# A change to a kernel

A Trainium2 kernel in Tile. Each change is traced through the code before it is run; then its result is given, and at the end why.

## The inputs

From the reference program:

~~~python
D_MODEL = 1024
BATCH = 1
SEQ = 512
DEPTH = 1
D_MIX = 2 * D_MODEL
D_ML = D_MIX // 2
N_ML_HEADS = 4
ML_HEAD_DIM = D_ML // N_ML_HEADS
QK_CONV = 4
ML_CHUNK = 128
D_CV = D_MIX - D_ML
CV_KERNEL = 31
N_IN = 2 * D_ML + D_ML + D_ML + 2 * N_ML_HEADS + 2 * D_CV
D_FF = ((8 * D_MODEL // 3 + 127) // 128) * 128
FFN_KERNEL = 3
N_MOD = 6
EPS = 1e-6
DEPTH_2 = 2
CHUNK = 64
Q_BLOCK = 128
N_MIXERS = 2
FOX_HEADS = 16
FOX_HEAD_DIM = D_MODEL // FOX_HEADS
HGRN_EXPAND = 128
HGRN_HEADS = D_MODEL // HGRN_EXPAND
HGRN_HEAD_DIM = HGRN_EXPAND
D_FF_2 = -(-8 * D_MODEL // (3 * 256)) * 256
N_FOX = (DEPTH_2 + 1) // 2
N_HGRN = DEPTH_2 // 2
_drawn_inputs = setup_inputs
def setup_inputs(seed=0):
    out = dict(first_inputs(seed))
    for name, value in second_inputs(seed + 1).items():
        if name != "x":
            out[name + "_2"] = value
    return out
def setup_inputs(seed=0):
    import zlib
    import numpy as np
    out = dict(_drawn_inputs(seed))
    spreads = {}
    factors = {'qk_conv_b': 8.0,
     'igate_b': 200.0,
     'cv_ln_b': 4.023,
     'ffn_conv_b': 3.252,
     'hgrn_gnorm_2': 133.042}
    for name, (base, spread) in spreads.items():
        noise = np.random.default_rng([zlib.crc32(name.encode()), seed]).standard_normal(out[name].shape)
        drawn = base * np.exp(spread * noise) if base else spread * noise
        out[name] = __import__('jax').numpy.asarray(drawn.astype(out[name].dtype))
    for name, factor in factors.items():
        out[name] = (out[name] * factor).astype(out[name].dtype)
    return out
~~~

## The kernel

This version passes the check below. Parts that the changes do not touch are left out, as marked.

~~~python
from contextlib import contextmanager
import numpy as np
import concourse.bass as bass
import concourse.tile as tile
from concourse import mybir
from concourse.masks import make_identity
F32 = mybir.dt.float32
F32R = mybir.dt.float32r
U8 = mybir.dt.uint8
AF = mybir.ActivationFunctionType
ALU = mybir.AluOpType
PSUM = bass.MemoryType.PSUM
T = 512
HALVES = (slice(0, 256), slice(256, 512))
# ... lines 15 to 20 left out
FOXH = 16
# ... lines 22 to 25 left out
    ("qk_conv_w", 64), ("qk_conv_b", 16), ("cv_dw_w", 248), ("ffn_conv_w", 132),
    ("ffn_conv_b", 44), ("norm_gains", 64), ("lb", 24), ("gnorm", 1), ("gate_b", 1), ("fox_b", 1),
]
PCOL = {}
_o = 0
for _n, _w in _PCOLS:
    PCOL[_n] = (_o, _w)
    _o += _w
NP_ = _o
def cols(v):
    v = np.asarray(v)
    v = v.reshape(-1, v.shape[-1] // 128, 128)
    return np.ascontiguousarray(v.transpose(2, 0, 1)).reshape(128, -1)
def units(w, starts):
    kb = w.shape[0] // 128
    u = np.stack([w[:, s:s + 128].reshape(kb, 128, 128).transpose(1, 0, 2) for s in starts])
    return np.ascontiguousarray(u).reshape(len(starts), 128, kb * 128)
def units_tok(w, start):
    u = []
    for g in range(4):
# ... lines 46 to 51 stand in the diff
    g = {k: np.asarray(v) for k, v in inp.items()}
    out = {}
    out["xT"] = np.ascontiguousarray(g["x"][0].reshape(T, KB, 128).transpose(2, 1, 0)).reshape(128, KB * T)
    P = np.zeros((128, NP_), np.float32)
    def put(name, a):
        o, w = PCOL[name]
        P[:a.shape[0], o:o + w] = a
    put("c", cols(g["c"]))
    put("ada_b", cols(g["ada_b"]))
    for n in ("mix_pre_g", "mix_post_g", "ffn_pre_g", "ffn_post_g", "ml_norm_g", "cv_dw_b", "cv_ln_g",
              "cv_ln_b", "qk_conv_b", "ffn_conv_b"):
        put(n, cols(g[n]))
    for n in ("qk_conv_w", "cv_dw_w", "ffn_conv_w"):
        put(n, cols(g[n][0]))
    put("norm_gains", cols(g["norm_gains_2"]))
    put("lb", cols(g["hgrn_lb_table_2"]))
    put("gnorm", cols(g["hgrn_gnorm_2"]))
    put("gate_b", np.concatenate([g["igate_b"][0], g["fgate_b"][0]])[:, None])
    put("fox_b", g["fox_b_f_2"][0][:, None])
    out["par"] = P
    a = g["ada_w"][0].reshape(KB, 128, 6, 8, 128)
    out["ada0"] = np.ascontiguousarray(a[:, :, 0:2].transpose(3, 1, 0, 2, 4)).reshape(8, 128, 2048)
    out["ada1"] = np.ascontiguousarray(a[:, :, 2:].reshape(KB, 128, 8, 512).transpose(2, 1, 0, 3)).reshape(8, 128, 4096)
    w = g["w_in"][0]
# ... lines 76 to 82 stand in the diff
    out["woh"] = units(w[:1024], seq(0, 8))
    out["woy"] = units(w[1024:], seq(0, 8))
    def ffn(tag, up, down, first, second):
        out["up" + tag] = units(up, [s for j in range(FFB) for s in (first + 128 * j, second + 128 * j)])
        for i, (c0, n) in enumerate(CHUNKS):
            out["dn%s%d" % (tag, i)] = units(down[c0 * 128:(c0 + n) * 128], seq(0, 8))
    ffn("a", g["ffn_up"][0], g["ffn_down"][0], FFB * 128, 0)
    for i, tag in enumerate("bc"):
# ... lines 91 to 102 stand in the diff
class Weights:
    def __init__(self, k, names):
        self.k = k
        self.src = [(n, u) for n, order in names for u in order]
        self.raw = []
        self.done = self.taken = 0
        self.ready = []
    def load(self, upto):
        k = self.k
        while len(self.raw) < min(upto, len(self.src)):
            n, u = self.src[len(self.raw)]
            ap = k.A[n]
            t = k.wp.tile([128, 1024], F32, name="w", tag="w", bufs=k.bufs["w"])[:, 0:ap.shape[2]]
            k.nc.sync.dma_start(t, ap[u])
            self.raw.append(t)
    def split(self, upto):
        k, nc = self.k, self.k.nc
        while self.done < min(upto, len(self.src)):
            self.load(self.done + 1)
            raw = self.raw[self.done]
            size = raw.shape[1]
            wh = k.wp.tile([128, 1024], F32R, name="wh", tag="wh", bufs=k.bufs["wh"])[:, 0:size]
            nc.scalar.copy(wh, raw)
            wl = k.wp.tile([128, 1024], F32R, name="wl", tag="wl", bufs=k.bufs["wl"])[:, 0:size]
            k.V.tensor_sub(wl, raw, wh.bitcast(F32))
            self.ready.append((wh, wl))
# ... lines 129 to 140 left out
    def take(self, n=128, ahead=2, load=True):
        self.split(self.taken + 1 + ahead)
        if load:
            self.load(self.taken + 1 + self.k.load_ahead)
        self.taken += 1
        v = lambda t: t.rearrange("p (k n) -> p k n", n=n)
        wh, wl = self.ready.pop(0)
        return v(wh), v(wl)
# ... lines 149 to 153 left out
class Out:
# ... lines 155 to 157 left out
    def square(self, m, hf):
        k = self.k
        c = slice(0, T) if hf is None else HALVES[hf]
# ... lines 161 to 163 left out
class Norm:
    def __init__(self, k, g, gn, name=None):
        self.k, self.g, self.gn, self.name = k, g, gn, name
        self.U, self.rb, self.n, self.done = [], {}, [0, 0], set()
        self.ss, self.last, self.box = None, {}, {"r": {}}
    def chain(self, out, hf):
# ... lines 170 to 175 left out
        while self.n[hf] < KB:
            yield
            self.upto(self.n[hf] + 1, hf)
    def upto(self, n, hf):
        while self.n[hf] < min(n, KB):
# ... lines 181 to 184 left out
    def block(self, j, hf):
# ... lines 186 to 191 left out
        nc.scalar.activation(hi, x, AF.Copy, scale=s)
        k.V.scalar_tensor_tensor(lo, x, s, hi.bitcast(F32), op0=ALU.mult, op1=ALU.subtract)
# ... lines 194 to 196 left out
    def pre(self, hf):
# ... lines 198 to 203 left out
        k.nc.scalar.copy(self.box["rb"][:, c], k.bcast(r))
        self.done.add(hf)
    def get(self, kb, hf):
        k = self.k
        while hf not in self.rb:
            k.slot()
        self.upto(kb + 2, hf)
        return self.U[kb]
    def finish(self):
        while len(self.done) < 2:
            self.k.slot()
        if self.name:
            self.k.dump(self.name, self.k.X)
class ModNorm:
# ... lines 218 to 220 left out
        self.U, self.rb, self.n, self.ss = [], {}, [0, 0], None
    def chain(self, out, hf):
# ... lines 223 to 238 left out
        for _ in range(3):
# ... lines 240 to 243 left out
        k.nc.scalar.copy(rb, k.bcast(r))
        self.rb[hf] = rb
    def get(self, kb, hf):
        k, c = self.k, HALVES[hf]
        while hf not in self.rb:
            k.slot()
        while self.n[hf] < min(kb + 2, KB):
# ... lines 251 to 279 left out
class Kernel:
    def __init__(self, tc, A, out, dump=None, stop=None):
        self.tc, self.nc, self.A, self.out = tc, tc.nc, A, out
        self.dump_fn, self.stop = dump, stop
        self.V, self.PE = self.nc.vector, self.nc.tensor
# ... lines 285 to 291 left out
    def blk(self, tag, dt=F32, shape=None):
        return self.bp.tile(shape or [128, T], dt, name=tag, tag=tag, bufs=self.bufs[tag])
    def tmp(self, dt=F32, shape=None):
        return self.blk("t", dt, shape)
    def mm(self, shape=None):
        return self.pp.tile(shape or [128, T], F32, name="mm", tag="mm", bufs=4)
    def ax(self, shape=None):
        return self.pp.tile(shape or [128, T], F32, name="ax", tag="ax", bufs=4)
    def small(self, shape, dt=F32, tag="sm", bufs=6):
        return self.sp.tile(shape, dt, name=tag, tag=tag, bufs=bufs)
    def const(self, shape, name, dt=F32):
        return self.cp.tile(shape, dt, name=name, tag=name)
    def p(self, name, i=0, n=1):
        o, _ = PCOL[name]
        return self.par[:, o + i:o + i + n]
    def post(self, fn, lag=1):
        self.posts.append([lag, fn])
    def slot(self):
        for e in self.posts:
            e[0] -= 1
        while self.posts and self.posts[0][0] < 0:
            self.posts.pop(0)[1]()
        while self.waiting and len(self.sides) < self.maxside:
            self.sides.append(self.waiting.pop(0))
        self.credit += self.rate
        while self.credit >= 1.0:
            self.credit -= 1.0
            for g in list(self.sides):
                if next(g, self) is self:
                    self.sides.remove(g)
            while self.waiting and len(self.sides) < self.maxside:
                self.sides.append(self.waiting.pop(0))
    def fill(self, gen, late=1000000):
        p = self.tc.cur_priority
        self.tc.cur_priority = p + late
        for _ in gen:
            pass
        self.tc.cur_priority = p
    def side(self, gen):
        self.waiting.append(gen)
    def flush_posts(self):
        while self.posts:
            self.posts.pop(0)[1]()
    def drain(self):
        while self.sides or self.waiting:
            self.credit = 0.0
            self.slot()
        self.flush_posts()
    def mm3(self, ps, lhs, rhs, start, stop):
        (lh, ll), (rh, rl) = lhs, rhs
        mm = self.PE.matmul
        mm(ps, lh, rh, start=start, stop=False)
        mm(ps, lh, rl, start=False, stop=False)
        mm(ps, ll, rh, start=False, stop=stop)
    def unit(self, U, evac, lag=1):
        wh, wl = self.W.take()
        ps = self.mm()
        kb = wh.shape[1]
        for k in range(kb):
            self.mm3(ps, (wh[:, k], wl[:, k]), U[k], k == 0, k == kb - 1)
            if k in (2, 5) or k == kb - 1:
                if k == kb - 1:
                    self.post(lambda: evac(ps), lag)
                self.slot()
    def unit_tok(self, U, evac, lag=1, ax=0):
        ws = [self.W.take(256), self.W.take(256)]
        mm = self.PE.matmul
        for tb in range(4):
            ts = slice(tb * 128, (tb + 1) * 128)
            ps = (self.ax if tb < ax else self.mm)([128, 256])
            for k in range(KB):
                wh, wl = ws[k // 4]
                lh, ll = U[k][0][:, ts], U[k][1][:, ts]
                mm(ps, lh, wh[:, k % 4], start=k == 0, stop=False)
                mm(ps, lh, wl[:, k % 4], start=False, stop=False)
                mm(ps, ll, wh[:, k % 4], start=False, stop=k == 7)
# ... lines 368 to 373 stand in the diff
        pss = [self.mm() for _ in range(n)]
        for k in range(kb):
            U = get(k)
            for (wh, wl), ps in zip(ws, pss):
                self.mm3(ps, (wh[:, k], wl[:, k]), U, k == 0, k == kb - 1)
            if k == kb - 1:
                for ps, ev in zip(pss, evacs):
                    self.post(lambda ps=ps, ev=ev: ev(ps), 0)
            self.slot()
    def group_halves(self, norm, evacs, extra=None, tag="Q"):
        n = len(evacs)
        ws = [self.W.take(ahead=(5 if n == 4 else 3) if i == 0 else 0, load=i == 0) for i in range(4)]
        ws += [self.W.take_blocks(tag) for _ in range(4, n)]
        pss = [self.mm() if i < 4 else self.ax() for i in range(n)]
        for hf, c in enumerate(HALVES):
            if hf == 0:
                key = lambda q: (q[0] + 2 * (q[1] == n - 1), q[1])
            else:
                key = lambda q: q if q[0] < 5 else (5 + q[1], q[0])
            seen = -1
            for e, (k, i) in enumerate(sorted(((k, i) for k in range(KB) for i in range(n)), key=key)):
                U = norm.get(k, hf)
# ... lines 396 to 399 left out
                self.mm3(pss[i][:, c], (ws[i][0][:, k], ws[i][1][:, k]), (U[0][:, c], U[1][:, c]), k == 0, k == KB - 1)
                if e % n == n - 1:
                    self.slot()
        norm.finish()
        for ps, ev in zip(pss, evacs):
            self.post(lambda ps=ps, ev=ev: ev(ps), 0)
        self.slot()
    def tail(self, F, out, evac, nxt, done=4):
        kb, n = len(F), KB - done
        ws = [self.W.take(ahead=n - 1 if i == 0 else 0, load=i == 0) for i in range(n)]
        pss = [self.mm() for _ in range(n)]
        for hf, c in enumerate(HALVES):
            for i, ((wh, wl), ps) in enumerate(zip(ws, pss)):
                for k in range(kb):
                    self.mm3(ps[:, c], (wh[:, k], wl[:, k]), (F[k][0][:, c], F[k][1][:, c]), k == 0, k == kb - 1)
                    if k == kb - 1:
                        self.post(lambda ps=ps, i=i, hf=hf: evac(done + i, ps, hf), 0 if i == n - 1 else 1)
                    if k in (kb // 2 - 1, kb - 1):
                        self.slot()
            self.sides.append(nxt.chain(out, hf))
    def tail_all(self, get, out, evac, nxt):
        ws = [self.W.take(ahead=3 if i == 0 else 0, load=i == 0) for i in range(4)]
        F = []
        for hf, c in enumerate(HALVES):
            pss = {}
            def run(i, k):
                (wh, wl), U = ws[i], F[k]
                self.mm3(pss[i][:, c], (wh[:, k], wl[:, k]), (U[0][:, c], U[1][:, c]), k == 0, k == KB - 1)
            def end(i, hf=hf):
                self.post(lambda ps=pss[i]: evac(i, ps, hf), 0 if i == KB - 1 else 1)
            todo = list(range(KB))
            if hf == 0:
                for i in range(4):
                    pss[i] = self.mm()
                for k in range(KB):
# ... lines 435 to 439 left out
                    self.slot()
                todo = todo[4:]
            for i in todo:
                if hf == 0:
                    ws.append(self.W.take_blocks("H"))
                pss[i] = self.mm()
                for k in range(KB):
# ... lines 447 to 449 left out
                    if k % 4 == 3:
                        self.slot()
            self.sides.append(nxt.chain(out, hf))
    def col_sums(self, ps, ss, more=()):
        src, n = [ss, *more], ps.shape[1]
        for i, a in enumerate(src):
            for tb in range(n):
                self.PE.matmul(ps[:, tb], a[:, tb * 128:(tb + 1) * 128], self.ones[:, 0:ps.shape[2]],
# ... lines 458 to 462 left out
    def bcast(self, r):
        n = r.shape[1]
        ps = self.ax([128, n * 128])
        for tb in range(n):
            self.PE.transpose(ps[:, tb * 128:(tb + 1) * 128], r[:, tb:tb + 1].to_broadcast([128, 128]), self.ident)
        return ps
    def rms(self, ss, n, more=()):
        tbs = ss.shape[1] // 128
        ps = self.ax([128, tbs, 128])
        self.col_sums(ps, ss, more)
        v = self.small([128, tbs], tag="v")
        self.V.tensor_scalar(v, ps[:, :, 0], 1.0 / n, EPS, op0=ALU.mult, op1=ALU.add)
# ... lines 475 to 483 left out
    def hilo(self, src, tag, tag2=None):
        nc = self.nc
        hi, lo = self.blk(tag, F32R), self.blk(tag2 or tag, F32R)
        nc.scalar.copy(hi, src)
# ... lines 488 to 513 left out
    def rows_hilo(self, src, tag):
        n = src.shape[0]
        hi, lo = self.blk(tag, F32R, [n, T]), self.blk(tag, F32R, [n, T])
        self.nc.scalar.copy(hi, src)
        self.V.tensor_sub(lo, src, hi.bitcast(F32))
        return hi, lo
    def row_bcast(self, rows, h):
        hi, lo = rows
        n = hi.shape[0]
        ps = self.ax()
        sel = self.identr[0:n, h:h + 1].to_broadcast([n, 128])
        self.PE.matmul(ps, sel, hi, start=True, stop=False)
        self.PE.matmul(ps, sel, lo, start=False, stop=True)
        return ps
    def ada_load(self, j):
        raw = [self.blk("H") for _ in range(4)]
# ... lines 530 to 532 left out
    def gemv(self, get, n):
        ps = self.ax([128, n])
        for k in range(KB):
            o = k % 4 * 32
            self.PE.matmul(ps[o:o + 32], self.cs[:, k:k + 1].to_broadcast([128, 32]), get(k), start=k < 4, stop=k >= 4)
        s = self.tmp(shape=[128, n])
        self.nc.scalar.copy(s, ps)
        return s
    def to_cols(self, s):
        n = s.shape[1] // 128
        ps = self.ax([128, n, 128])
        for i in range(n):
            self.PE.matmul(ps[:, i], s[:, i * 128:(i + 1) * 128], self.sel4.to_broadcast([128, 128]), start=i == 0, stop=i == n - 1)
        return ps
    def ada_part(self, m, i, tag, tag2):
# ... lines 548 to 553 left out
        def work():
            for k in range(KB):
# ... lines 556 to 558 left out
                else:
                    self.V.scalar_tensor_tensor(acc, src, self.cs[:, k:k + 1], acc, op0=ALU.mult, op1=ALU.add)
# ... lines 561 to 567 left out
    def start(self):
# ... lines 569 to 573 left out
        for n in (2, 3):
            self.W.load(n)
# ... lines 576 to 581 left out
        self.V.scalar_tensor_tensor(self.cs, th, 1.0, half_c, op0=ALU.add, op1=ALU.mult)
# ... lines 583 to 587 left out
        nc.scalar.copy(wgh, wgv)
        self.V.tensor_sub(wgl, wgv, wgh.bitcast(F32))
        rows, ms, U = {}, {}, []
# ... lines 591 to 593 left out
        def gain(j):
            ps = self.to_cols(rows.pop(j))
            m, gp = self.small([128, 2], tag="m0"), self.small([128, 1], tag="gp")
            self.V.tensor_tensor(m, ps[:, :, 0], self.p("ada_b", 0, 16).rearrange("p (i j) -> p i j", j=8)[:, :, j],
                                 op=ALU.add)
            self.V.scalar_tensor_tensor(gp, m[:, 1:2], 1.0, self.p("mix_pre_g", j), op0=ALU.add, op1=ALU.mult)
# ... lines 600 to 620 left out
        nc.scalar.copy(rb, self.bcast(r))
        norm(0)
        gain(0)
        ws = [self.W.take(ahead=0, load=False)]
# ... lines 625 to 628 left out
        ws.append(self.W.take(ahead=0, load=False))
        norm(2)
        gates = self.ax([8, T])
        pss = [self.mm() for _ in range(4)] + [self.ax() for _ in range(2)]
        done = [0] * 6
        for s in range(KB):
# ... lines 635 to 639 left out
            if s == 1:
                ws.append(self.W.take(ahead=0, load=False))
            elif 1 < s < 5:
                ws.append(self.W.take_blocks("G" if s == 2 else "Y"))
            if s + 3 < KB:
                if s < 3:
                    self.W.load(s + 4)
                raws.append(self.ada_load(s + 3))
            def run(part):
                for i, k in part:
                    wh, wl = ws[i]
                    self.mm3(pss[i], (wh[:, k], wl[:, k]), U[k], k == 0, k == KB - 1)
# ... lines 652 to 668 left out
        return U, gates, pss
    def first(self):
        nc = self.nc
        with self.tc.manual_schedule(engines={mybir.EngineType.DVE, mybir.EngineType.Activation}):
            U, gates, pss = self.start()
# ... lines 674 to 681 left out
        def conv(j):
# ... lines 683 to 685 left out
            for s in range(1, CVK):
                w = (30 - s) * 8 + j
                self.V.scalar_tensor_tensor(y[:, s:], G[j][:, :T - s], cvw[:, w:w + 1], y[:, s:],
                                            op0=ALU.mult, op1=ALU.add)
# ... lines 690 to 695 left out
                self.V.tensor_add(ysum[0], ysum[0], y)
        ysum = []
        mod = self.const([128, 32], "mod")
        fins = []
        def ev_a(j):
            def f(ps):
                g = self.blk("G")
                self.V.scalar_tensor_tensor(g, th_.pop(j), 1.0, ps, op0=ALU.add, op1=ALU.mult)
                G.append(g)
                self.fill(conv(j))
            return f
        for ps, ev in zip(pss, [ev_gt(0), ev_a(0), ev_gt(1), ev_a(1), ev_gt(2), ev_a(2)]):
            self.post(lambda ps=ps, ev=ev: ev(ps), 0)
        self.slot()
        self.side(self.gate_chain(gates))
        for j in range(3, 8):
            self.unit(U, ev_gt(j))
            self.unit(U, ev_a(j))
            if j in (4, 6):
# ... lines 715 to 721 stand in the diff
                w = lambda j: self.p("qk_conv_w", j * 16 + blk)
                t = self.tmp()
                nc.scalar.activation(t, ps, AF.Identity, scale=w(3), bias=self.p("qk_conv_b", blk))
                for s in range(1, 4):
                    self.V.scalar_tensor_tensor(t[:, s:], ps[:, :T - s], w(3 - s), t[:, s:], op0=ALU.mult, op1=ALU.add)
                q = self.blk("Q")
                nc.scalar.activation(q, t, AF.Silu)
                qk[h, i] = q
            return f
        def ev_o(i):
            def f(ps):
                tho[i] = self.blk("Q")
                nc.scalar.activation(tho[i], ps, AF.Tanh, scale=0.5)
# ... lines 735 to 749 stand in the diff
        X = self.X = self.load_x()
        def ev_h(n):
            def f(ps):
                mix.y[n] = self.blk("Q")
                nc.scalar.copy(mix.y[n], ps)
            return f
        def getH(k):
            while H[k] is None:
                self.slot()
            return H[k]
        yhl = []
        self.side(self.y_chain(Y, ysum[0], yhl))
        fins.append(self.ada_part(mod, 2, "U", "U"))
        self.rate = 1.5
        self.group(4, getH, [ev_h(n) for n in range(4)])
        self.rate = 1.0
        Hs = [getH(k) for k in range(KB)]
        for n in range(4, 8):
            self.unit(Hs, ev_h(n))
# ... lines 769 to 775 left out
        def ev_y(n, ps, hf):
            c = slice(0, T) if hf is None else HALVES[hf]
            self.V.tensor_add(mix.y[n][:, c], mix.y[n][:, c], ps[:, c])
            mix.square(n, hf)
        def getY(k):
            while len(yhl) <= k:
                self.slot()
# ... lines 783 to 785 left out
        def modulation():
            for _ in range(5):
# ... lines 788 to 790 left out
            for _ in range(9):
# ... lines 792 to 797 left out
            self.V.scalar_tensor_tensor(gp2, sc2, 1.0, self.p("ffn_pre_g", 0, 8), op0=ALU.add, op1=ALU.mult)
# ... lines 799 to 812 left out
    def gate_chain(self, ps):
        nc = self.nc
        g8 = self.blk("Q", shape=[8, T])
        self.V.tensor_scalar(g8, ps, self.p("gate_b")[0:8], None, op0=ALU.add)
# ... lines 817 to 825 left out
        self.PE.matmul(psA, selI, g8, start=True, stop=False)
        self.PE.matmul(psA, selF, F, start=False, stop=True)
        psF = self.ax([4, T])
        self.PE.matmul(psF, self.ident[0:8, 4:8], F, start=True, stop=True)
        yield
        Ar = self.blk("Q", shape=[4, T])
        self.V.tensor_copy(Ar, psA)
        M = self.blk("Q", shape=[4, T])
        self.V.tensor_tensor_scan(M, Ar, Ar, 0.0, op0=ALU.max, op1=ALU.max)
        mt = self.blk("Q", shape=[4, T])
        self.V.tensor_add(mt, M, psF)
        negM = self.tmp(shape=[4, T])
        self.V.tensor_scalar(negM, M, -1.0, None, op0=ALU.mult)
        self.negM = self.rows_hilo(negM, "rb")
        yield
        yield
        pc = self.ax([128, 2, 4, 4])
        for tb in range(4):
            ts = slice(tb * 128, (tb + 1) * 128)
            self.PE.matmul(pc[:, 0, tb], Ar[:, ts], self.ident[0:4, 0:4], start=True, stop=True)
            self.PE.matmul(pc[:, 1, tb], mt[:, ts], self.ident[0:4, 0:4], start=True, stop=True)
        yield
        self.acol = self.const([128, 4, 4], "acol")
        self.V.tensor_copy(self.acol, pc[:, 0])
# ... lines 850 to 856 stand in the diff
        q, k = [qk[h, 0], qk[h, 1]], [qk[h, 2], qk[h, 3]]
        self.dump("qk%d" % h, q + k)
        nb = self.row_bcast(self.negM, h)
        yield
        E = []
        for sb in range(4):
            n = T - sb * 128
            e = self.tmp()
            nc.scalar.activation(e[:, :n], nb[:, sb * 128:], AF.Exp, bias=self.acol[:, sb, h:h + 1])
            nc.gpsimd.affine_select(out=e[:, 0:128], in_=e[:, 0:128], pattern=[[1, 128]],
                                    compare_op=ALU.is_ge, fill=0.0, base=0, channel_multiplier=-1)
            E.append(e)
        def scores(sb):
            n = T - sb * 128
            s = self.ax()
            for d in range(2):
                self.PE.matmul(s[:, :n], k[d][:, sb * 128:(sb + 1) * 128], q[d][:, sb * 128:],
                               start=d == 0, stop=d == 1)
            return s
        def mul(sb, s):
            n = T - sb * 128
            self.V.scalar_tensor_tensor(E[sb][:, :n], s[:, :n], 1.0 / 16, E[sb][:, :n], op0=ALU.mult, op1=ALU.mult)
        s0 = scores(0)
        yield
        s1 = scores(1)
        mul(0, s0)
        yield
        s2, s3 = scores(2), scores(3)
        mul(1, s1)
        yield
        mul(2, s2)
        mul(3, s3)
        ds = self.tmp()
        self.V.tensor_copy(ds[:, 0:128], E[0][:, 0:128])
        self.V.tensor_add(ds[:, 128:], E[0][:, 128:], E[1][:, 0:384])
# ... lines 892 to 897 stand in the diff
            ps = self.ax()
            c0 = (h % 2) * 256 + e * 128
            for sb in range(4):
                self.PE.matmul(ps[:, sb * 128:], V[sb][h // 2][:, c0:c0 + 128], E[sb][:, :T - sb * 128],
                               start=sb == 0, stop=sb == 3)
            num.append(ps)
            if e:
                yield
                sq = self.tmp()
                nc.scalar.activation(sq, ps, AF.Square)
            else:
                yield
                nc.scalar.activation(ssq, ps, AF.Square)
        yield
        pc = self.ax([128, 8, 64])
        self.col_sums(pc[:, 0:4], ssq, [sq])
        self.col_sums(pc[:, 4:8], ds)
        yield
        d2 = self.small([128, 4], tag="d2")
        nc.scalar.activation(d2, pc[:, 4:8, 0], AF.Square)
        self.V.tensor_max(d2, d2, self.em2[:, :, h])
        self.V.tensor_scalar(d2, d2, EPS, None, op0=ALU.mult)
        v = self.small([128, 4], tag="v")
        self.V.scalar_tensor_tensor(v, pc[:, 0:4, 0], 1.0 / 256, d2, op0=ALU.mult, op1=ALU.add)
# ... lines 922 to 927 left out
        nc.scalar.copy(rbs, rb)
# ... lines 929 to 933 left out
        while 2 * h + 1 not in tho:
            yield
        for e in range(2):
            hb = h * 2 + e
            t = hn[e]
            self.V.scalar_tensor_tensor(t, tho[hb], 1.0, t, op0=ALU.add, op1=ALU.mult)
            self.dump("h%d" % hb, [t])
            H[hb] = self.hilo(t, "H")
    def y_chain(self, Y, ys, out):
        nc = self.nc
        for _ in range(3):
            yield
        mu = self.ax()
        self.PE.matmul(mu, self.ones, ys, start=True, stop=True)
        vs = self.blk("ss")
        for j in range(8):
            yield
            self.V.scalar_tensor_tensor(Y[j], mu, -1.0 / D, Y[j], op0=ALU.mult, op1=ALU.add)
# ... lines 952 to 960 left out
        nc.scalar.copy(rb, self.bcast(r))
# ... lines 962 to 968 left out
    def cum_logsig(self, out, x, n):
# ... lines 970 to 977 left out
        self.V.scalar_tensor_tensor(b, x, 0.0, a, op0=ALU.min, op1=ALU.subtract)
        for tb in range(4):
            ts = slice(tb * 128, (tb + 1) * 128)
            self.V.tensor_tensor_scan(out[:, ts], self.ones[0:n, :], b[:, ts],
                                      0.0 if tb == 0 else out[:, tb * 128 - 1:tb * 128],
                                      op0=ALU.mult, op1=ALU.add)
    def residual(self, x, y, rb, g):
        t = self.tmp(shape=list(x.shape))
        self.V.tensor_mul(t, y, rb)
        self.V.scalar_tensor_tensor(x, t, g, x, op0=ALU.mult, op1=ALU.add)
    def ffn(self, norm, nxt, beside=lambda j: None):
# ... lines 989 to 1005 left out
        def ev_u(j, F):
            def f(ps):
# ... lines 1008 to 1010 left out
                F.append(self.hilo(s, "H"))
            return f
        def ev_d(ci, m, ps, hf=None):
            c = slice(0, T) if hf is None else HALVES[hf]
            if ci == 0:
                acc[m] = self.blk("Y")
                nc.scalar.copy(acc[m], ps)
# ... lines 1018 to 1021 left out
        for ci, (c0, n) in enumerate(CHUNKS):
            F = []
            js = list(range(c0, c0 + n))
            if ci == 0:
                m = 3
                self.group_halves(norm, [e for j in range(m) for e in (ev_g(j), ev_u(j, F))], tag="H" if box is None else "G")
                js = js[m:]
            for j in js:
                beside(j)
                self.unit(norm.U, ev_g(j))
                self.unit(norm.U, ev_u(j, F), lag=0 if j == c0 + n - 1 else 1)
            def getF(k):
                while len(F) <= k:
                    self.slot()
# ... lines 1036 to 1043 left out
    def ffn_conv(self, ps, b):
# ... lines 1045 to 1047 left out
        nc.scalar.activation(t, ps, AF.Identity, scale=w(2), bias=self.p("ffn_conv_b", b))
        for s in (1, 2):
            self.V.scalar_tensor_tensor(t[:, s:], ps[:, :T - s], w(2 - s), t[:, s:], op0=ALU.mult, op1=ALU.add)
# ... lines 1051 to 1053 left out
    def proj_out(self, O, nxt):
        out = Out(self)
        def ev(m, ps, hf=None):
            c = slice(0, T) if hf is None else HALVES[hf]
            if out.y[m] is None:
                out.y[m] = self.blk("Y")
            self.nc.scalar.copy(out.y[m][:, c], ps[:, c])
            out.square(m, hf)
        def get(k):
            while O[k] is None:
                self.slot()
# ... lines 1065 to 1071 left out
    def fox(self, norm, nxt):
        nc = self.nc
        U, box = norm.U, norm.box
        wfh, wfl = self.wf
        V = [[self.blk("G") for _ in range(2)] for _ in range(4)]
# ... lines 1077 to 1080 left out
        half = lambda b: slice(b * 64, (b + 1) * 64)
        def ev_q(p):
            def f(ps):
                v = self.blk("Q")
                self.V.scalar_tensor_tensor(v, ps, -0.125, box["rb"], op0=ALU.mult, op1=ALU.mult)
                qs[p] = [self.blk("Y", F32R) for _ in range(2)]
                for b, q in enumerate(qs[p]):
                    nc.scalar.copy(q[half(b)], v[half(b)])
                    self.V.tensor_sub(q[half(1 - b)], v[half(b)], q[half(b)].bitcast(F32))
            return f
        def ev_k(p):
            def f(ps):
                v = self.blk("Q")
                self.V.tensor_mul(v, ps, box["rb"])
                hi, lo = [self.blk("Y", F32R) for _ in range(2)], self.blk("Q", F32R)
                for b, k in enumerate(hi):
                    nc.scalar.copy(k[half(b)], v[half(b)])
                    nc.scalar.copy(k[half(1 - b)], v[half(b)])
                    self.V.tensor_sub(lo[half(b)], v[half(b)], k[half(b)].bitcast(F32))
                ks[p] = hi, lo
# ... lines 1101 to 1107 stand in the diff
        def first(ps):
            for _ in range(3):
                next(gate)
            ev_q(0)(ps)
        self.group_halves(norm, [first, ev_k(0), ev_q(1), ev_k(1)], extra=extra)
# ... lines 1113 to 1120 stand in the diff
            self.side(self.fox_pair(p, qs, ks, V, O))
        self.proj_out(O, nxt)
    def fox_gate(self, ps, box):
        nc = self.nc
        fl = self.tmp(shape=[FOXH, T])
        self.V.tensor_mul(fl, ps, box["rb"][0:FOXH])
        self.V.tensor_scalar(fl, fl, self.p("fox_b")[0:FOXH], None, op0=ALU.add)
        Z = self.tmp(shape=[64, T])
        self.V.memset(Z, 0.0)
        C = Z[0:FOXH]
        yield
        yield from self.cum_logsig(C, fl, FOXH)
        yield
        rows = self.blk("Q", F32R)
        for o in (0, 64):
            nc.scalar.copy(rows[o:o + 64], Z)
            self.V.tensor_sub(rows[o + 32:o + 32 + FOXH], C, rows[0:FOXH].bitcast(F32))
        self.C = rows
    def fox_pair(self, p, qs, ks, V, O):
        nc = self.nc
        mm = self.PE.matmul
        while p not in ks or getattr(self, "C", None) is None:
            yield
        for _ in range(4 if p == 0 else 2):
# ... lines 1145 to 1151 left out
        def logits(*tbs):
            L = [self.ax() for _ in range(2)]
# ... lines 1154 to 1158 left out
            for tb, o in zip(tbs, out):
                for b in range(2):
                    mm(o[b], q[b][:, tb * 128:tb * 128 + 128], k[b][:, :tb * 128 + 128], start=tb == tbs[0], stop=False)
            for tb, o in zip(tbs, out):
                for b in range(2):
                    hs = slice(b * 64, (b + 1) * 64)
                    mm(o[b], q[b][hs, tb * 128:tb * 128 + 128], kl[hs, :tb * 128 + 128], start=False, stop=False)
                    mm(o[b], sel[b], self.C[hs, :tb * 128 + 128], start=False, stop=False)
            for tb, o in zip(tbs, out):
                for b in range(2):
                    mm(o[b][:, tb * 128:], self.identr, self.maskr, start=False, stop=tb == tbs[-1])
# ... lines 1170 to 1188 left out
        for tb in (3, 2, 0, 1):
# ... lines 1190 to 1193 left out
        def trans(bank, b, *tbs):
            o = 0
            for tb in tbs:
                for sb in range(tb + 1):
                    self.PE.transpose(bank[:, o:o + 128], pr[b][tb][:, sb * 128:(sb + 1) * 128], self.ident)
# ... lines 1199 to 1202 left out
        nc.scalar.copy(e3[0], T3[0])
# ... lines 1204 to 1206 left out
        nc.scalar.copy(e2[0], T2[0])
# ... lines 1208 to 1212 left out
        nc.scalar.copy(e1, T1)
# ... lines 1214 to 1216 left out
        for tb, sb in blocks:
            for b in range(2):
                h = 2 * p + b
                mm(po[b * 64:(b + 1) * 64, tb * 128:(tb + 1) * 128],
# ... lines 1221 to 1223 left out
        if self.dump_fn:
            t = self.tmp()
            nc.scalar.copy(t, po)
            self.dump("foxo%d" % p, [t])
        O[p] = self.hilo(po, "H")
    def lower_bound(self):
# ... lines 1230 to 1247 left out
        self.V.tensor_scalar(self.oml, self.lb, -1.0, 1.0, op0=ALU.mult, op1=ALU.add)
# ... lines 1249 to 1265 left out
    def fox_setup(self):
# ... lines 1267 to 1271 left out
        wfv = wf.rearrange("p (k n) -> p k n", n=FOXH)
        nc.scalar.copy(wfh, wfv)
        self.V.tensor_sub(wfl, wfv, wfh.bitcast(F32))
# ... lines 1275 to 1284 left out
        nc.scalar.copy(self.maskr, maskb)
    def hgrn(self, norm, nxt):
        nc = self.nc
        U, box = norm.U, norm.box
        Fs, qs, gs, O = {}, {}, {}, [None] * 8
        V = [[None] * 2 for _ in range(4)]
        def ev_f(h):
            def f(ps):
                t = self.tmp()
                self.V.tensor_mul(t, ps, box["rb"])
                nc.scalar.activation(t, t, AF.Sigmoid)
                f = self.blk("G")
                self.V.tensor_scalar(f, t, self.oml[:, h:h + 1], self.lb[:, h:h + 1], op0=ALU.mult, op1=ALU.add)
                Fs[h] = f
            return f
        def ev_q(h):
            def f(ps):
                q = self.blk("Q")
                self.V.tensor_mul(q, ps, box["rb"])
                qs[h] = q
            return f
        def ev_g(h):
            def f(ps):
                g = self.blk("Q")
                self.V.tensor_mul(g, ps, box["rb"])
                nc.scalar.activation(g, g, AF.Silu)
                gs[h] = g
            return f
        def ev_v(g):
# ... lines 1314 to 1320 stand in the diff
        for h in range(6, 8):
            self.unit(U, ev_f(h))
        self.maxside, self.rate = 3, 1.1
        for h in range(6):
# ... lines 1325 to 1332 stand in the diff
        self.unit_tok(U, ev_v(3))
        for h in (6, 7):
            self.unit(U, ev_g(h))
        self.proj_out(O, nxt)
    def hgrn_head(self, h, Fs, qs, gs, V, O):
        nc = self.nc
        while h not in Fs:
            yield
        kk, bl = Fs[h], self.blk("Q")
        nc.scalar.activation(bl, kk, AF.Ln)
        self.V.tensor_scalar(kk, kk, -1.0, 1.0, op0=ALU.mult, op1=ALU.add)
        yield
        for tb in range(4):
            ts = slice(tb * 128, (tb + 1) * 128)
            self.V.tensor_tensor_scan(bl[:, ts], self.ones, bl[:, ts], 0.0, op0=ALU.mult, op1=ALU.add)
        while h not in qs:
            yield
        q = qs[h]
        mm = self.PE.matmul
        pd = self.ax()
        for i in range(4):
            ts = slice(i * 128, (i + 1) * 128)
            mm(pd[:, ts], kk[:, ts], q[:, ts], start=True, stop=True)
        Pd = self.tmp()
        i4 = lambda a: a.rearrange("p (i n) -> p i n", n=128)
        def factors(B):
# ... lines 1359 to 1361 left out
            W = self.tmp()
            self.V.tensor_sub(v(W)[:, :, 0], bm, v(bl)[:, :, 0])
            self.V.tensor_sub(v(W)[:, :, 1], v(bl)[:, :, 1], bm)
            nc.scalar.activation(W, W, AF.Exp)
            return W
        def mult(B, W):
            v = lambda a: a.rearrange("p (n two b) -> p n two b", two=2, b=B)
            self.V.tensor_mul(v(W)[:, :, 0], v(W)[:, :, 0], v(kk)[:, :, 0])
            self.V.tensor_mul(v(W)[:, :, 1], v(W)[:, :, 1], v(q)[:, :, 1])
        def prod(W):
            ps = self.ax()
            for i in range(4):
                ts = slice(i * 128, (i + 1) * 128)
                mm(ps[:, ts], W[:, ts], W[:, ts], start=True, stop=True)
# ... lines 1376 to 1381 left out
        W = factors(Bs[0])
        yield
        self.V.tensor_tensor(i4(Pd), i4(pd), self.ident[:, None, :].to_broadcast([128, 4, 128]), op=ALU.mult)
        ps = None
        for li, B in enumerate(Bs):
            mult(B, W)
# ... lines 1388 to 1391 left out
            ps = prod(W)
            W = Wn
# ... lines 1394 to 1411 left out
        mm(po1[:, 0], tile_(EL, 0), tile_(ER, 0), start=True, stop=True)
        mm(po1[:, 1], tile_(EL, 2), tile_(ER, 2), start=True, stop=True)
        po2 = self.ax([128, 2, 256])
        for i, l in enumerate((3, 1)):
            for j, r in enumerate((1, 3)):
                mm(po2[:, i, j * 128:(j + 1) * 128], tile_(EL, l), tile_(ER, r), start=True, stop=True)
        yield
        P1 = EL[:, 0:256].rearrange("p (i n) -> p i n", i=2)
        nc.scalar.copy(P1, po1)
        P2 = ER.rearrange("p (i n) -> p i n", i=2)
        nc.scalar.copy(P2, po2)
        yield
        while V[3][h // 4] is None or h not in gs:
# ... lines 1425 to 1427 left out
        for i in range(4):
            mm(tile_(po, i), vs(i), tile_(Pd, i), start=i == 0, stop=False)
        mm(tile_(po, 1), vs(0), P1[:, 0], start=False, stop=False)
        mm(tile_(po, 3), vs(2), P1[:, 1], start=False, stop=False)
        mm(po[:, 256:], vs(0), P2[:, 0], start=False, stop=False)
        mm(po[:, 256:], vs(1), P2[:, 1], start=False, stop=True)
        yield
        sq = self.tmp()
        nc.scalar.activation(sq, po, AF.Square)
        yield
        r = self.rms(sq, 128)
        yield
        rbo = self.bcast(r)
        yield
        rbs = self.tmp()
        nc.scalar.copy(rbs, rbo)
        o = self.tmp()
        self.V.scalar_tensor_tensor(o, po, self.p("gnorm"), rbs, op0=ALU.mult, op1=ALU.mult)
        self.V.tensor_mul(o, o, gs[h])
        self.dump("hgo%d" % h, [o])
        O[h] = self.hilo(o, "H")
    def run(self):
        tc, nc = self.tc, self.nc
        self.bufs = {"w": 3, "wh": 4, "wl": 4, "X": 8, "U": 16, "Y": 8, "G": 8, "Q": 8, "H": 16, "t": 8, "rb": 2, "ss": 3, "wg": 1, "wgs": 2}
        every = lambda n: [(n, range(self.A[n].shape[0]))]
# ... lines 1453 to 1459 stand in the diff
            for i, (c0, n) in enumerate(CHUNKS):
                out += some("up" + tag, 2 * c0, 2 * (c0 + n)) + every("dn%s%d" % (tag, i))
# ... lines 1462 to 1476 stand in the diff
                tc.tile_pool(name="bp", bufs=1) as self.bp, tc.tile_pool(name="wp", bufs=1) as self.wp, \
                tc.tile_pool(name="pp", bufs=1, space=PSUM) as self.pp, tc.manual_schedule(engines={mybir.EngineType.PE, mybir.EngineType.SP}):
            self.W = Weights(self, names)
            self.setup()
            norm, beside = self.first()
            nxt = Norm(self, self.gm2, self.gains(0, 0), "x2")
            self.ffn(norm, nxt, beside)
            if self.stop == 1:
                return
            norm, nxt = nxt, Norm(self, self.gains(0, 1), self.gains(0, 2), "xmid0")
            self.fox(norm, nxt)
            if self.stop == 2:
                return
            norm, nxt = nxt, Norm(self, self.gains(0, 3), self.gains(1, 0), "xend0")
            self.ffn(norm, nxt)
            if self.stop == 3:
                return
            norm, nxt = nxt, Norm(self, self.gains(1, 1), self.gains(1, 2), "xmid1")
            self.hgrn(norm, nxt)
# ... lines 1496 to 1500 left out
def kernel(**inputs):
# ... lines 1502 to 1510 left out
    y = np.asarray(r.results[0]["out_0_dram"]).reshape(128, KB, T)
    return np.ascontiguousarray(y.transpose(2, 1, 0)).reshape(1, T, D)
~~~

## The check

Each version is built for the chip and then run in the instruction-level simulator with its race detector on. The run must end, and the outputs must be finite and agree with the reference within bounds. A version can fail by a data race, a semaphore race, a deadlock, NaN or inf, wrong values, a read of memory that it has not written, or a refusal by the build. The simulator fills memory that was never written with NaN and refuses most reads of bytes that still belong to an earlier tile. Tile gives a tile its slot at its first write; tiles of one tag take their slots in the order in which the code first writes them, while other ready work may be reordered; a deadlock over slots is found when the kernel is built.

## Change 1, to the kernel above

~~~diff
--- before.py
+++ after.py
@@ -46,6 +46,9 @@
         blk = w[:, start + g * 256:start + (g + 1) * 256].reshape(2, 4, 128, 256)
         u.append(blk.transpose(0, 2, 1, 3).reshape(2, 128, 1024))
     return np.ascontiguousarray(np.concatenate(u))
+def units_wide(w, start):
+    blk = w[:, start:start + 512].reshape(4, 2, 128, 512)
+    return np.ascontiguousarray(blk.transpose(0, 2, 1, 3)).reshape(4, 128, 1024)
 def seq(start, n):
     return [start + 128 * i for i in range(n)]
 def layout(inp):
@@ -76,7 +79,7 @@
     out["wgate"] = np.ascontiguousarray(w[:, 4096:4104].reshape(KB, 128, 8).transpose(1, 0, 2)).reshape(128, 64)
     glu = 4104
     out["wglu"] = units(w, [s for j in range(8) for s in (glu + 1024 + 128 * j, glu + 128 * j)])
-    out["wv"] = units_tok(w, 2048)
+    out["wv"] = np.concatenate([units_wide(w, 2048 + 512 * g) for g in range(2)])
     out["wqk"] = units(w, [s for h in range(NH) for b in (0, 1024) for s in seq(b + 256 * h, 2)])
     out["wo"] = units(w, seq(3072, 8))
     w = g["w_out"][0]
@@ -91,12 +94,12 @@
         ffn(tag, g["ffn_w_in_2"][i], g["ffn_w_out_2"][i], 0, FFB * 128)
     w = g["fox_w_in_2"][0]
     out["wff"] = np.ascontiguousarray(w[:, 3072:].reshape(KB, 128, FOXH).transpose(1, 0, 2)).reshape(128, 8 * FOXH)
-    out["wfv"] = units_tok(w, 2048)
+    out["wfv"] = np.concatenate([units_tok(w, 2048)[:4], units_wide(w, 2048 + 512)])
     out["wfqk"] = units(w, [s for p in range(8) for s in (128 * p, 1024 + 128 * p)])
     out["wfo"] = units(g["fox_w_out_2"][0], seq(0, 8))
     w = g["hgrn_w_in_2"][0]
     out["whf"] = units(w, seq(1024, 8))
-    out["whv"] = units_tok(w, 2048)
+    out["whv"] = np.concatenate([units_wide(w, 2048), units_tok(w, 2048)[4:]])
     out["whqg"] = units(w, [s for h in range(8) for s in (128 * h, 3072 + 128 * h)])
     out["who"] = units(g["hgrn_w_out_2"][0], seq(0, 8))
     return out
@@ -368,6 +371,23 @@
                 if k in (3, 7):
                     if k == 7:
                         self.post(lambda tb=tb, ps=ps: evac(tb, ps), lag)
+                    self.slot()
+    def unit_wide(self, U, evac, lag=1):
+        mm = self.PE.matmul
+        pss = [self.mm() for _ in range(4)]
+        for u in range(4):
+            wh, wl = self.W.take(512)
+            for tb in range(4):
+                ts = slice(tb * 128, (tb + 1) * 128)
+                ps = pss[tb]
+                for k in (2 * u, 2 * u + 1):
+                    lh, ll = U[k][0][:, ts], U[k][1][:, ts]
+                    mm(ps, lh, wh[:, k % 2], start=k == 0, stop=False)
+                    mm(ps, lh, wl[:, k % 2], start=False, stop=False)
+                    mm(ps, ll, wh[:, k % 2], start=False, stop=k == 7)
+                if u == 3:
+                    self.post(lambda tb=tb, ps=ps: evac(tb, ps), lag)
+                if tb != 2:
                     self.slot()
     def group(self, n, get, evacs, kb=KB, ahead=1):
         ws = [self.W.take(ahead=n - 1 + ahead if i == 0 else 0, load=i == 0) for i in range(n)]
@@ -715,7 +735,7 @@
                 fins.append(self.ada_part(mod, j // 2 - 2, "H", "H"))
         V = [[self.blk("X") for _ in range(2)] for _ in range(4)]
         H = [None] * 8
-        qk, tho = {}, {}
+        qk, tho, vdone = {}, {}, set()
         def ev_qk(h, i):
             def f(ps):
                 blk = (i // 2) * 8 + h * 2 + i % 2
@@ -735,15 +755,18 @@
             return f
         def ev_v(h):
             def f(tb, ps):
-                nc.scalar.copy(V[tb][h // 2][:, (h % 2) * 256:(h % 2) * 256 + 256], ps)
+                nc.scalar.copy(V[tb][h // 2], ps)
+                if tb == 3:
+                    vdone.add(h // 2)
             return f
         for h in range(NH):
             for i in range(4):
                 self.unit(U, ev_qk(h, i))
                 if h == 1 and i % 2 == 1:
                     fins.pop(0)()
-            self.unit_tok(U, ev_v(h))
-            self.side(self.ml_head(h, qk, V, tho, H))
+            self.side(self.ml_head(h, qk, V, tho, H, vdone))
+            if h % 2 == 0:
+                self.unit_wide(U, ev_v(h))
             for i in range(2):
                 self.unit(U, ev_o(2 * h + i))
         mix = Out(self)
@@ -850,7 +873,7 @@
         self.em2 = self.const([128, 4, 4], "em2")
         nc.scalar.activation(self.em2, pc[:, 1], AF.Exp, scale=-2.0)
         self.dump("gates", [Ar, mt])
-    def ml_head(self, h, qk, V, tho, H):
+    def ml_head(self, h, qk, V, tho, H, vdone):
         nc = self.nc
         while (h, 3) not in qk:
             yield
@@ -892,6 +915,8 @@
         self.V.tensor_add(ds[:, 256:], ds[:, 256:], E[2][:, 0:256])
         self.V.tensor_add(ds[:, 384:], ds[:, 384:], E[3][:, 0:128])
         yield
+        while h // 2 not in vdone:
+            yield
         num = []
         ssq = self.tmp()
         for e in range(2):
@@ -1101,7 +1126,8 @@
             return f
         def ev_v(g):
             def f(tb, ps):
-                nc.scalar.activation(V[tb][g // 2][:, (g % 2) * 256:(g % 2) * 256 + 256], ps, AF.Copy,
+                c = g % 2 * 256
+                nc.scalar.activation(V[tb][g // 2][:, c:c + ps.shape[1]], ps, AF.Copy,
                                      scale=box["r"][tb // 2][:, tb % 2:tb % 2 + 1])
             return f
         gate = self.fox_gate(fl, box)
@@ -1113,8 +1139,10 @@
         self.maxside, self.rate = 2, 1.0
         self.side(gate)
         for p in range(8):
-            if p % 2 == 0:
+            if p in (0, 2):
                 self.unit_tok(U, ev_v(p // 2), ax=2 if p == 0 else 0)
+            if p == 4:
+                self.unit_wide(U, ev_v(2))
             if p >= 2:
                 self.unit(U, ev_q(p))
                 self.unit(U, ev_k(p))
@@ -1314,7 +1342,8 @@
             def f(tb, ps):
                 if V[tb][g // 2] is None:
                     V[tb][g // 2] = self.blk("Y")
-                nc.scalar.activation(V[tb][g // 2][:, (g % 2) * 256:(g % 2) * 256 + 256], ps, AF.Copy,
+                c = g % 2 * 256
+                nc.scalar.activation(V[tb][g // 2][:, c:c + ps.shape[1]], ps, AF.Copy,
                                      scale=box["r"][tb // 2][:, tb % 2:tb % 2 + 1])
             return f
         self.group_halves(norm, [ev_f(h) for h in range(6)])
@@ -1325,8 +1354,10 @@
             self.side(self.hgrn_head(h, Fs, qs, gs, V, O))
             self.unit(U, ev_q(h))
             self.unit(U, ev_g(h))
-            if h % 2 == 0:
-                self.unit_tok(U, ev_v(h // 2))
+            if h == 0:
+                self.unit_wide(U, ev_v(0))
+            if h == 4:
+                self.unit_tok(U, ev_v(2))
         for h in (6, 7):
             self.side(self.hgrn_head(h, Fs, qs, gs, V, O))
             self.unit(U, ev_q(h))
@@ -1453,7 +1484,10 @@
         some = lambda n, a, b: [(n, range(a, b))]
         names = every("wglu")
         for h in range(NH):
-            names += some("wqk", 4 * h, 4 * h + 4) + some("wv", 2 * h, 2 * h + 2) + some("wo", 2 * h, 2 * h + 2)
+            names += some("wqk", 4 * h, 4 * h + 4)
+            if h % 2 == 0:
+                names += some("wv", 2 * h, 2 * h + 4)
+            names += some("wo", 2 * h, 2 * h + 2)
         names += every("woh") + every("woy")
         def ffn(tag):
             out = []
@@ -1462,15 +1496,15 @@
             return out
         names += ffn("a") + some("wfqk", 0, 4)
         for p in range(8):
-            if p % 2 == 0:
-                names += some("wfv", p, p + 2)
+            if p % 2 == 0 and p < 6:
+                names += some("wfv", p, p + (4 if p == 4 else 2))
             if p >= 2:
                 names += some("wfqk", 2 * p, 2 * p + 2)
         names += every("wfo") + ffn("b") + every("whf")
         for h in range(6):
             names += some("whqg", 2 * h, 2 * h + 2)
-            if h % 2 == 0:
-                names += some("whv", h, h + 2)
+            if h in (0, 4):
+                names += some("whv", h, h + (4 if h == 0 else 2))
         names += some("whqg", 12, 13) + some("whqg", 14, 15) + some("whv", 6, 8) + some("whqg", 13, 14) + some("whqg", 15, 16)
         names += every("who") + ffn("c")
         with tc.tile_pool(name="cp", bufs=1) as self.cp, tc.tile_pool(name="sp", bufs=8) as self.sp, \
~~~

### Trace

1. Hunks in order.
 - `units_wide`: host array [4,128,1024].
 - `wv`, `wfv`, `whv`: repacked, 8 units each.
 - `unit_wide`: four "mm" PSUM tiles open at once, four `take(512)`, 12 slots.
 - `first`: `vdone` added; `ev_v` copies 512 columns; `ml_head` is queued before the V unit; wide runs at h = 0, 2.
 - `ml_head`: waits on `vdone` before `num`.
 - fox: `ev_v` width is `ps.shape[1]`; wide at p = 4, none at p = 6.
 - hgrn: same width; wide at h = 0, `unit_tok` for group 2 at h = 4, group 3 unchanged.
 - `names`: reordered to match.

2. Layout. `w[:, start:start+512].reshape(4, 2, 128, 512)` has axes u, k%2, p, n. After the transpose and reshape, partition p of unit u holds rows (2u)·128+p and (2u+1)·128+p. `take(512)` views it as [128,2,512], so `wh[:, k % 2]` for k in (2u, 2u+1) is weight block k. At u=0, k=0,1; at u=2, k=4,5; at u=3, k=6,7. Start is at k=0 and stop at k=7, once per tile. The contraction is right.

3. Columns and stream order.
 - `wv`: units 0-3 are columns 2048-2559, units 4-7 are 2560-3071. `names` gives 0..3 at h=0 and 4..7 at h=2, after `wqk` and before `wo`; the code takes qk, wide, o.
 - `wfv`: units 0-3 are tok groups 0 and 1, units 4-7 the wide half. `names` gives 0-1, 2-3, 4-7 at p = 0, 2, 4, at p = 2 and 4 before that p's `wfqk`; calls agree.
 - `whv`: units 0-3 wide, 4-5 group 2, 6-7 group 3. `names` gives 0-3 after `whqg` 0,1, then 4-5 after `whqg` 8,9, then the unchanged 6-7. Calls agree. A stream mismatch is closed.

4. Evacuation ranges. In `first`, `nc.scalar.copy(V[tb][h // 2], ps)` is [128,512] to [128,512]. Fox g=0 writes 0-255, g=1 256-511, and g=2 with width 512 writes all of V[tb][1]. Hgrn g=0 fills V[tb][0]; g=2 and g=3 write the halves of V[tb][1]. No column is missed or exceeded. ACT reading PSUM and writing SBUF is legal.

5. Four interleaved accumulation groups: does one `start` clear another's bits? The Trainium skill's PSUM page says a first matmul clears the bits of its 2 KiB bank. Each `self.mm()` is [128,512] fp32, exactly one bank, so the four groups lie in four banks. N = 512 meets the one-bank limit.

6. Weight slots, with `wh` bufs 4. `take` at unit u splits up to u+2, whose first write needs unit u-2's slot. All of u-2's matmuls are issued before take(u), since each trip of `for u` finishes its four tb first. Units u-1, u, u+1, u+2 make four. Closed.

7. PSUM slots: four "mm" tiles, bufs 4, while the previous unit's evacuation is still pending. The previous `unit` posts with lag 1, then slots once, leaving count 0. In wide, u=0 tb=0 writes pss[0], then a slot pops that post. tb=1 writes pss[1] and slots; tb=2 and tb=3 follow. Two earlier units can hold slots: the older is evacuated already, the newer at this first slot. The tile needing the newest slot is pss[3], and its release is traced two slots earlier. PE waits on that evacuation without it needing a later PE instruction, provided its SBUF slots are free; steps 9 to 11 test that.

8. `ml_head` is now queued before V exists. Could it read V unwritten? At wide slot 1 the posts run before the sides, so `(h,3)` is in `qk`. Slots 1-5 trace nb, the four score groups and ds, none touching V. Then `while h // 2 not in vdone: yield` holds. At u=3 the posts for tb 0..3 enter: tb0 pops at slot 11, tb1 at 12, tb2 and tb3 at the next unit's first slot, in order. `vdone.add` follows the tb=3 copy, and earlier tb were popped before it. Heads 1 and 3 find 0 and 1 present. Every V read is traced after its write.

9. What does the waiting head hold? Four E and ds, five of eight "t"; its "ax" tiles were read by the E activations and `mul`. An odd head then has 6 o-slots and 12 qk-slots, 18, before the next head; its printed yields are about 10, with a few possibly in omitted lines, and its `tho` comes at slot 7. So two heads do not normally hold E together. "Q": head h's q and k are freed by scores at slot 4, before both tho tiles and the next four are needed. No cycle appears.

10. Fox "Y": 8 buffers, 4 per pair, so pair 3 needs pair 1's release, and pss[3] forces only `ev_k(3)`'s read of its bank, into a "Q" tile, after 2 slots of wide where `unit_tok` allowed about 6. Pair 1 is queued after the first 8 slots; wide begins after about 28, leaving some 20 slots for its logits, even if the gate uses a few. At the far end, p=6 loses 8 slots while p=4 gains 4. Pair 4 is queued near slot 46, `ev_q(6)` is traced near 56, and PE needs that bank again only four units later, near 65. Logits come early in `fox_pair`, but its yields are partly left out, so the margin is an estimate.

11. Hgrn "Q": 8 buffers, 3 per head (bl, q, g), `maxside` 3. Slots: q0,g0 1-6; wide 7-18; h1 19-24; h2 25-30; h3 31-36; h4 37-42; tok 43-50. Near slot 37 heads 1, 2, 3 can hold nine between them, so g3 waits for head 1 to free q or bl. PE needs g3's bank again at the second token block of `unit_tok`, near slot 45. Head 1 began at 19, so it has some 25 slots at rate 1.1 for its levels. That is plausibly enough; `Bs` and the loop's yields are left out, so it is not proved. This is tighter than before the change, when a token unit stood between heads 2 and 3.

12. Hgrn V readiness: `while V[3][h // 4] is None or h not in gs`. In wide the tb order is 0..3, so V[3][0] is created last, with all 512 columns. Heads 4 and 5 use group 2, queued before `ev_g(5)`; for head 4, V[3][1] is set by the last tb of group 2. Heads 6 and 7 get `gs` after group 3. Closed.

13. Forecast. Layout, order, PSUM banks and V readiness all close. The riskiest new read is `ml_head`'s V read, closed by `vdone.add(h // 2)` under `tb == 3`. The remaining risk is a slot deadlock in hgrn or fox, resting on yields not printed; the counts that can be formed leave slack. A pass is forecast.

Verdict before the run: it passes the check (chance of passing: 69 in 100).

### Result

The version passed the check. It also gave the right result on a Trainium2 chip.

## Why change 1 passed

A near version read memory that it had not written, or went out of bounds:

~~~text
RuntimeError: Attempt to read data for sbuf tensor X_1341 (id: 235) accessed memory that's potentially conflicting with
  - X_95 (line 296, 
~~~

From that version to this one:

~~~diff
--- before.py
+++ after.py
@@ -736,5 +736,5 @@
         V = [[self.blk("X") for _ in range(2)] for _ in range(4)]
         H = [None] * 8
-        qk, tho = {}, {}
+        qk, tho, vdone = {}, {}, set()
         def ev_qk(h, i):
             def f(ps):
@@ -757,4 +757,6 @@
             def f(tb, ps):
                 nc.scalar.copy(V[tb][h // 2], ps)
+                if tb == 3:
+                    vdone.add(h // 2)
             return f
         for h in range(NH):
@@ -763,5 +765,5 @@
                 if h == 1 and i % 2 == 1:
                     fins.pop(0)()
-            self.side(self.ml_head(h, qk, V, tho, H))
+            self.side(self.ml_head(h, qk, V, tho, H, vdone))
             if h % 2 == 0:
                 self.unit_wide(U, ev_v(h))
@@ -872,5 +874,5 @@
         nc.scalar.activation(self.em2, pc[:, 1], AF.Exp, scale=-2.0)
         self.dump("gates", [Ar, mt])
-    def ml_head(self, h, qk, V, tho, H):
+    def ml_head(self, h, qk, V, tho, H, vdone):
         nc = self.nc
         while (h, 3) not in qk:
@@ -914,4 +916,6 @@
         self.V.tensor_add(ds[:, 384:], ds[:, 384:], E[3][:, 0:128])
         yield
+        while h // 2 not in vdone:
+            yield
         num = []
         ssq = self.tmp()
~~~

The place most likely to break is `ml_head`'s read of V. Change 1 queues the head before `self.unit_wide(U, ev_v(h))`; the earlier kernel ran `self.unit_tok(U, ev_v(h))` first and then `self.side(...)`, which protected it.

With one step per slot, an even head reaches `num` at the sixth of the wide unit's 12 slots. The V copies are posted only at `u == 3`: tb 0 pops at slot 11, tb 1 at 12, tb 2 and 3 at the next unit's first slot. `while h // 2 not in vdone: yield` holds the head until `vdone.add(h // 2)`, which follows the copy for tb 3.

The near version has the same early queueing but neither of these lines. Its matmuls are therefore traced against V tiles that no instruction has yet written. The message fits: a read of an "X" tile, `X_1341`, meets bytes of an earlier "X" tile, `X_95`, and V comes from `self.blk("X")`. The message is cut and names no instruction, so which V tile and which matmul is likely, not shown.

The deciding rule is the stated check: a tile gets its slot at its first write, and most reads of bytes that still belong to an earlier tile are refused.

The trace in hindsight. Step 8 decided it: it counted slots 1-5 before V, placed the four copies, and tied them to `vdone`. The near version's failure confirms that the wait is needed.

The recount gives 12 wide slots, 18 slots to the next head in step 9, 28 before the fox wide unit in step 10, and slot 45 for the bank in step 11.

Steps 9, 10 and 11 rested partly on left-out yields and on estimated margins. The pass settles that no deadlock arises from the "t", "Q", "Y" and "mm" slots in this build; it does not give the size of the slack.

To carry over. When a generator that reads a tile is queued before the unit that fills it, count the slots to its first read and to the last posted write, and find the flag that holds the read back until that write has been traced.
